# A change to a kernel

A Trainium2 kernel in raw Bass. Each change is traced through the code before it is run; then its result is given, and at the end why.

## The inputs

From the reference program:

~~~python
D_MODEL = 1024
BATCH = 1
SEQ = 1024
DEPTH = 2
DEC_BATCH = 1
DEC_SEQ = 32
PAST_LEN = 128
CHUNK = 64
N_EVEN = (DEPTH + 1) // 2
N_ODD = DEPTH // 2
PLE_DIM = 256
NORM_EPS = 1e-6
NEG_INF = -1e30
CONV_W = 4
A_WIDTH = D_MODEL // 2
A_BLOCKS = 8
A_BLK = A_WIDTH // A_BLOCKS
RG_C = 8.0
B_HEADS = 8
B_KV_HEADS = 2
B_HEAD_DIM = 64
B_GROUPS = B_HEADS // B_KV_HEADS
B_Q = B_HEADS * B_HEAD_DIM
B_KV = B_KV_HEADS * B_HEAD_DIM
WINDOW = 128
WIN_CHUNKS = WINDOW // CHUNK
L0_IN = 2 * A_WIDTH + B_Q + 2 * B_KV
L0_MIX = A_WIDTH + B_Q
C_WIDTH = D_MODEL
C_HEADS = 4
C_HEAD_DIM = C_WIDTH // C_HEADS
C_QK_BLK = 4
L1_IN = 3 * C_WIDTH + 2 * C_HEADS
D_FF = ((8 * D_MODEL + 3 * 256 - 1) // (3 * 256)) * 256
kernel_name = 'hybrid_streaming_rglru_swa_mlstm_step'
~~~

The reference program's inputs, by name, type and shape:

~~~text
x_prompt: float32 [1, 1024, 1024]
x_sample: float32 [1, 32, 1024]
cache_a_conv: float32 [1, 1, 3, 512]
state_a_h: float32 [1, 1, 512]
cache_b_k: float32 [1, 1, 128, 2, 64]
cache_b_v: float32 [1, 1, 128, 2, 64]
cache_c_conv: float32 [1, 1, 3, 1024]
state_c_C: float32 [1, 1, 4, 256, 256]
state_c_n: float32 [1, 1, 4, 256]
state_c_m: float32 [1, 1, 4]
p_prompt: float32 [2, 1, 1024, 256]
p_sample: float32 [2, 1, 32, 256]
norm_mix_g: float32 [2, 1024]
norm_ffn_g: float32 [2, 1024]
final_g: float32 [1024]
ab_w_in: float32 [1, 1024, 1792]
ab_conv_w: float32 [1, 4, 512]
ab_conv_b: float32 [1, 512]
ab_w_r: float32 [1, 8, 64, 64]
ab_b_r: float32 [1, 512]
ab_w_i: float32 [1, 8, 64, 64]
ab_b_i: float32 [1, 512]
ab_lambda: float32 [1, 512]
ab_sinks: float32 [1, 8]
ab_w_out: float32 [1, 1024, 1024]
c_w_in: float32 [1, 1024, 3080]
c_b_gate: float32 [1, 8]
c_conv_w: float32 [1, 4, 1024]
c_conv_b: float32 [1, 1024]
c_w_q: float32 [1, 256, 4, 4]
c_w_k: float32 [1, 256, 4, 4]
c_norm_g: float32 [1, 1024]
c_w_out: float32 [1, 1024, 1024]
ffn_w_in: float32 [2, 1024, 5632]
ffn_w_out: float32 [2, 2816, 1024]
ple_w_proj: float32 [2, 256, 1024]
ple_w_gate: float32 [2, 1024, 1024]
~~~

## The kernel

This version passes the check below. Parts that the changes do not touch are left out, as marked.

~~~python
from contextlib import ExitStack
import numpy as np
import concourse.bass as bass
from concourse import mybir
F32 = mybir.dt.float32
F32R = mybir.dt.float32r
ALU = mybir.AluOpType
ACT = mybir.ActivationFunctionType
AX = mybir.AxisListType
ds = bass.ds
P = 128
D = 1024
KT = D // P
TP, TS = 1024, 32
TOK = TP + TS
NT = 3
TW = TOK // NT
# ... lines 18 to 20 left out
AT = 4
# ... lines 22 to 28 left out
H = 4
# ... lines 30 to 38 left out
B0_FFN = B0_OUT + B_OUT0
B0_PLE = B0_FFN + B_FFN
B1_GATE = B0_PLE + B_PLE
# ... lines 42 to 45 left out
B1_FFN = B1_OUT + 8
B1_PLE = B1_FFN + B_FFN
NBLK = B1_PLE + B_PLE
NW = 4
NRAW = 2
# ... lines 51 to 57 left out
NVEC = (_at + 7) // 8 * 8
# ... lines 59 to 61 left out
        self.eng, self.sem, self.n = eng, sem, 0
# ... lines 63 to 70 left out
def build(nc, I, O):
    with ExitStack() as ctx:
# ... lines 73 to 75 left out
        def sem(name):
            return ctx.enter_context(nc.semaphore(name))
# ... lines 78 to 84 left out
        raw = at("raw", 0, [P, NRAW, KT * P])
        wh = at("wh", o_wh, [P, NW, KT, P], F32R)
# ... lines 87 to 98 left out
        ybuf = at("ybuf", m, [P, KT, TOK])
# ... lines 100 to 111 left out
        seeds = at("seeds", o_vecs + NVEC + 288, [P, 24])
# ... lines 113 to 144 left out
        cols = at("cols", c + 3712, [P, CH, 4, H])
        decay = at("decay", c + 3856, [P, CH, H])
# ... lines 147 to 150 left out
        vb = at("vb", c + 6580, [P, H, HC + 1])
        ob = at("ob", c + 7608, [P, H, HC])
        cs = at("cs", c + 8632, [P, H, 2, HC + 1])
        kw = at("kw", c + 10688, [P, KT, P])
        dw = at("dw", c + 11712, [P, H, P])
        sw = at("sw", c + 12224, [P, H, P])
        hb = at("hb", c + 12736, [P, H, HC])
# ... lines 158 to 160 left out
        iq = at("iq", m + 14784, [P, H, HC + 1])
# ... lines 162 to 166 left out
        xsave = nc.dram_tensor("xsave", [P, KT, TOK], F32, kind="Internal").ap()
        vod = nc.dram_tensor("vod", [CH, P, 2 * D], F32, kind="Internal").ap()
        raw_landed = [sem(f"raw_landed{i}") for i in range(NRAW)]
# ... lines 170 to 176 stand in the diff
        acc_free = sem("acc_free")
        init_done = sem("init_done")
        vec_in = sem("vec_in")
# ... lines 180 to 188 left out
        lam_exp = sem("lam_exp")
        sp_ready = sem("sp_ready")
# ... lines 191 to 195 left out
        cconv_sent = sem("cconv_sent")
        m_kept = sem("m_kept")
        m_sent = sem("m_sent")
        c_sent = sem("c_sent")
        y_sent = sem("y_sent")
        x_in = sem("x_in")
        xt_in = [sem(f"xt_in{i}") for i in range(NT)]
        sq_ready = sem("sq_ready")
        sq_added = sem("sq_added")
        ss_done = sem("ss_done")
        rt_ready = sem("rt_ready")
        rstd_ready = sem("rstd_ready")
        xt_ready = sem("xt_ready")
# ... lines 209 to 220 left out
        y_ready = sem("y_ready")
# ... lines 222 to 224 left out
        fill_free = sem("fill_free")
# ... lines 226 to 299 left out
        def tail_acc(phase, u):
            return DONE0[phase] + sum(tt < NT - 1 for _, tt in TAIL[phase][SKIP[phase]:u + 1])
        def tail_free(phase, u):
# ... lines 303 to 311 stand in the diff
            return DONE0["in0"] + sum(tt < NT - 1 for _, tt in IN0[:u + 1])
        def in0_read(p):
            return FREE0["in0"] + max(u for u, (q, _) in enumerate(IN0) if q == p) + 1
# ... lines 315 to 318 left out
        def q_filled(n):
            last = (q_cols(n)[0] + q_cols(n)[1] - 1) // TW
            return 4 * last
# ... lines 322 to 341 left out
        def hilo(pe, out, whi, wlo, mhi, mlo, first, last):
            pe.matmul(out, whi, mhi, start=first, stop=False)
            pe.matmul(out, whi, mlo, start=False, stop=False)
            return pe.matmul(out, wlo, mhi, start=False, stop=last)
        @block.sync
        def _(sp):
            for p, b in enumerate((0, 1, 2, 3, 4, 5, 10, 11, 12, 13, 6, 7, 8, 9)):
                sp.wait_ge(raw_free, p + 1)
                sp.dma_start(raw[:, p % NRAW, :], I["wstream"][b]).then_inc(raw_landed[p % NRAW], 16)
                if p == 3:
                    sp.dma_start(ua[:, :, 3 + TP:6 + TP], I["a_conv"]).then_inc(m0_in, 16)
                    sp.dma_start(lbd[:, :, :, :], I["lbd"]).then_inc(m0_in, 16)
                    sp.dma_start(ident[:, :], I["ident"]).then_inc(m0_in, 16)
                    sp.dma_start(kt[:, 9 * P:10 * P], I["kc"]).then_inc(m0_in, 16)
                    sp.dma_start(vtok[:, 9, :], I["vc"]).then_inc(m0_in, 16)
            for i in range(B_IN0 // NRAW, NBLK // NRAW):
# ... lines 358 to 363 stand in the diff
            pool.memset(seeds[:, 1:2], 0.0).then_inc(block_done, NW)
            pool.memset(seeds[:, 2:3], 0.0).then_inc(acc_free, 6)
            pool.memset(seeds[:, 3:4], 0.0).then_inc(down_added, DA)
            pool.memset(seeds[:, 4:5], 0.0).then_inc(silu_done, 2)
            for j, s_ in enumerate((rt_ready, rstd_ready, ss_done, xt_ready, xl_ready, cl_ready, num_read, cup_read,
                                    hb_ready, htr_done, ple_added)):
                pool.memset(seeds[:, 8 + j:9 + j], 0.0).then_inc(s_, 1)
            for j in range(2):
                pool.memset(seeds[:, 20 + j:21 + j], 0.0).then_inc(stage_out[j], 16)
            pool.memset(seeds[:, 6:7], 0.0).then_inc(zero_ready, 1)
            zero = seeds[:, 6:7].to_broadcast([P, KT * P])
            pool.wait_ge(zero_ready, 1)
            later = {B0_FFN + 2: XLN["ffn0"] + KT * NT, B1_FFN + 2: XLN["ffn1"] + KT * NT,
                     B1_GATE + 1: XLN["mix1"] + KT * 2, B1_GATE + 2: XLN["mix1"] + KT * NT}
            for b in range(NBLK):
                j, r = b % NW, b % NRAW
                pool.wait_ge(raw_landed[r], 16 * (b // NRAW + 1))
                pool.wait_ge(block_done, b + 1)
# ... lines 382 to 385 left out
                hi = wh[:, j, :, :].rearrange("p k c -> p (k c)")
                lo = wl[:, j, :, :].rearrange("p k c -> p (k c)")
                if b in ACT_HIGH:
                    pool.wait_ge(high_made, ACT_HIGH.index(b) + 1)
                else:
                    pool.tensor_tensor(hi, raw[:, r, :], zero, ALU.add).then_inc(hi_made, 1)
                    pool.wait_ge(hi_made, b + 1 - sum(a < b for a in ACT_HIGH))
                pool.tensor_tensor(lo, raw[:, r, :], hi.bitcast(F32), ALU.subtract).then_inc(raw_free, 1)
        def split_count(b):
            return b + 1 + NRAW
        def done_count(b):
            return b + 1 + NW
        @block.tensor
        def _(pe):
# ... lines 400 to 409 left out
            def tail_phase(phase, b0, ni, xl_at=None, last_chunk=None):
                for u, (j, tt) in enumerate(TAIL[phase]):
# ... lines 412 to 418 left out
                    pe.wait_ge(raw_free, split_count(b0 + j))
                    pe.wait_ge(acc_free, tail_free(phase, u) - 6)
# ... lines 421 to 427 left out
                    mm.then_inc(acc_done if tt < NT - 1 else block_done, 1)
# ... lines 429 to 431 left out
            def dense(slot, b, free, bank0, xl_at=None):
                pe.wait_ge(raw_free, split_count(b))
                for tt in range(NT):
                    pe.wait_ge(acc_free, free + tt + 1)
# ... lines 436 to 556 left out
            def ffn(layer, b0):
                xl_at = XLN[f"ffn{layer}"]
                c0 = FCH * layer
                def up(cx, b, slot0, first=False):
                    for f in range(2):
                        pe.wait_ge(raw_free, split_count(b + 2 * f + 1))
                        for tt in range(NT):
                            pair = 6 * cx + 3 * f + tt
                            if first and f == 0:
                                out = f"out{layer}"
                                last = max(u for u in range(18, 24) if tail_bank(out, u) in (2 * tt, 2 * tt + 1))
# ... lines 568 to 679 left out
            for half in range(2):
                for i in range(0, 2):
                    for pr in range(2):
# ... lines 683 to 686 left out
                        for j in range(CH):
# ... lines 688 to 690 left out
                            pe.wait_ge(acc_free, FREE0["vo1"] - 6 + 9 * pair + j + 1)
# ... lines 692 to 699 left out
                            else:
                                mm.then_inc(block_done, 2)
# ... lines 702 to 732 left out
            def chunk(n, last):
# ... lines 734 to 755 left out
                for h in (2, 3):
                    if n != 1:
                        across(h)
# ... lines 759 to 765 stand in the diff
                        pe.wait_ge(cup_read, 1 + 8 * n + u - 3)
                    pe.matmul(bank((0, 1, 4, 5)[u % 4], HC + 1), kw[:, u, :], vb[:, u // 2, :],
                              start=True, stop=True).then_inc(cup_done, 1)
            pe.wait_ge(acc_free, FREE0["vo1"] + 72)
# ... lines 770 to 781 left out
            ffn(1, B1_FFN)
# ... lines 783 to 785 left out
        def _(dve):
            step = Steps(dve, dve_step)
            def rstd_of(ni, tt):
                g = 3 * ni + tt
                dve.wait_ge(rt_ready, 1 + g + 1)
                dve.reciprocal(rstd[:, tt * TW:(tt + 1) * TW], rt[:, :]).then_inc(rstd_ready, 1)
            def low(ni, tt, k):
                sl = slice(tt * TW, (tt + 1) * TW)
# ... lines 794 to 799 left out
            def add_squares(ni, u):
                sums, sqb = tail_sums(ni)
                tt = TAIL[PHASE[ni]][u][1]
                sl = slice(tt * TW, (tt + 1) * TW)
# ... lines 804 to 806 left out
            def final(tt, k):
                sl = slice(tt * TW, (tt + 1) * TW)
                dve.wait_ge(rstd_ready, 1 + 3 * 4 + tt + 1)
                dve.scalar_tensor_tensor(ybuf[:, k, sl], x[:, k, sl], vec("g_fin", k), rstd[:, sl],
                                         ALU.mult, ALU.mult).then_inc(xt_ready, 1)
            def tail_phase(ni, add):
                skip = SKIP[PHASE[ni]]
# ... lines 814 to 823 stand in the diff
                    if ni < 4 and u >= 17:
                        for k in (0, 1):
# ... lines 826 to 836 stand in the diff
                        low(ni, 1, k)
                    for k in range(KT):
                        low(ni, 2, k)
# ... lines 840 to 846 stand in the diff
                        final(2, k)
            def unit_wait(tt, done, b):
                if tt < NT - 1:
                    dve.wait_ge(acc_done, done)
                else:
                    dve.wait_ge(block_done, done_count(b))
            def tail_unit_wait(phase, b0, u):
# ... lines 854 to 856 left out
                else:
                    dve.wait_ge(block_done, done_count(b0 + j))
            def out_phase(phase, b0, ni, layer):
                def add(u):
                    j, tt = TAIL[phase][u]
                    tail_unit_wait(phase, b0, u)
                    xs = x[:, j, tt * TW:(tt + 1) * TW]
                    dve.tensor_tensor(xs, bank(tail_bank(phase, u)), xs, ALU.add).then_inc(acc_free, 1)
# ... lines 865 to 871 left out
            def ffn(layer):
# ... lines 873 to 884 left out
                def hidden(cx, b, par):
                    def scale(v):
# ... lines 887 to 890 left out
                        else:
                            dve.wait_ge(block_done, done_count(b + 2 * f + 1))
# ... lines 893 to 905 left out
                def add(cx, b, rest=None):
                    for u in range(24):
# ... lines 908 to 912 left out
                        if u % 12 == 11:
                            dve.wait_ge(block_done, done_count(b + u // 12))
# ... lines 915 to 919 left out
                b0 = (B0_FFN, B1_FFN)[layer]
# ... lines 921 to 930 left out
            def ple(layer, b0):
# ... lines 932 to 939 left out
                dve.wait_ge(acc_free, free)
                ni = 2 + 2 * layer
                clear_sums(ni)
                def add(u):
# ... lines 944 to 946 left out
                    dve.tensor_tensor(prod[:, u % 2, :], sig[:, u % 2, :], pp[:, j, sl], ALU.mult).then_inc(acc_free, 1)
                    dve.wait_ge(acc_free, free + u + 1)
                    dve.tensor_tensor(x[:, j, sl], prod[:, u % 2, :], x[:, j, sl], ALU.add).then_inc(ple_added, 1)
                tail_phase(ni, add)
            def log1p(z, e, q, p):
                step(dve.tensor_scalar(z, e, 2.0, None, ALU.add))
                step(dve.reciprocal(z, z))
                step(dve.tensor_tensor(z, z, e, ALU.mult))
                step(dve.tensor_tensor(q, z, z, ALU.mult))
                step(dve.tensor_scalar(p, q, 1.0 / 19.0, None, ALU.mult))
                for d in range(17, 1, -2):
                    step(dve.scalar_tensor_tensor(p, p, 1.0 / d, q, ALU.add, ALU.mult))
                step(dve.scalar_tensor_tensor(p, p, 1.0, z, ALU.add, ALU.mult))
# ... lines 960 to 969 left out
            dve.scalar_tensor_tensor(ab, lam, -1.0, lam, ALU.mult, ALU.max).then_inc(lam_abs, 1)
# ... lines 971 to 979 left out
            def in0_out(u):
                p, tt = IN0[u]
                sl = slice(tt * TW, (tt + 1) * TW)
                if tt < NT - 1:
                    dve.wait_ge(acc_done, in0_done(u))
                else:
                    dve.wait_ge(block_done, done_count(B0_IN + p))
# ... lines 987 to 989 left out
                if p < 5:
                    dst, sample, off = (ua[:, p, :], 6 + TP, 3) if p < 4 else (kt[:, :], 10 * P, P)
                    if tt < NT - 1:
                        dve.tensor_tensor(dst[:, off + tt * TW:off + (tt + 1) * TW], src, r, ALU.mult).then_inc(acc_free, 1)
# ... lines 994 to 999 left out
                    dve.tensor_tensor(dst[:, sample:sample + TS], src[:, LAST:TW], r[:, LAST:TW], ALU.mult).then_inc(acc_free, 1)
                else:
                    dst = vt[:, sl] if p == 5 else ga[:, p - 6, sl] if p < 10 else qt0[:, p - 10, sl]
                    dve.tensor_tensor(dst, src, r, ALU.mult).then_inc(acc_free, 1)
# ... lines 1004 to 1006 left out
            for k in range(KT):
                low(0, 0, k)
# ... lines 1009 to 1014 stand in the diff
            outs(2, 3)
            for k in range(KT):
                low(0, 2, k)
            rstd_of(0, 1)
            input_sum(2)
            outs(4, 5, 6, 7)
            rstd_of(0, 2)
            dve.wait_ge(init_done, 2 + AT + 4)
            dve.wait_ge(m0_in, 16 * 5)
            outs(8)
            def conv(t):
                dve.wait_ge(acc_free, in0_read(t))
# ... lines 1027 to 1033 left out
                        step(ins)
                    else:
                        ins.then_inc(uc_ready, 1)
# ... lines 1037 to 1048 stand in the diff
                l1, l3 = lr1[t % 2], lr3[t % 2]
                dve.tensor_tensor(l3[:, :], l3[:, :], uc[t % 2][:, :], ALU.mult).then_inc(iu_done, 1)
                if t < AT - 1:
# ... lines 1052 to 1067 left out
            dve.wait_ge(h_ready, AT)
            outs(27)
            for t in range(AT):
# ... lines 1071 to 1074 left out
                dve.tensor_tensor(ga[:, t, TP:TOK], ua[:, t, SA:CA], ga[:, t, TP:TOK], ALU.mult).then_inc(y_ready, 1)
            step.wait()
            dve.wait_ge(y_ready, AT)
# ... lines 1078 to 1123 left out
            def y_low(tt):
                sl = slice(tt * TW, (tt + 1) * TW)
                dve.wait_ge(yh_ready, tt + 1)
                dve.tensor_tensor(xl[:, 0:4, sl], ga[:, :, sl], xh[:, 0:4, sl].bitcast(F32),
                                  ALU.subtract).then_inc(mix_low, 1)
# ... lines 1129 to 1132 left out
            def fill_add(f):
                j, tt = TAIL["out0"][f - 8]
                dve.wait_ge(fill_done, 4 + f - 8 + 1)
                if f == 8:
                    dve.wait_ge(x_in, 16)
                xs = x[:, j, tt * TW:(tt + 1) * TW]
                dve.tensor_tensor(xs, bank(7), xs, ALU.add).then_inc(fill_free, 1)
            def fill_out(f):
                j, tt = f % 4, 1 + f // 4
                sl = slice(tt * TW, (tt + 1) * TW)
                if tt < NT - 1:
                    dve.wait_ge(fill_done, f + 1)
                else:
                    dve.wait_ge(block_done, done_count(B0_IN + 10 + j))
                dve.tensor_tensor(qt0[:, j, sl], bank(7), rstd[:, sl], ALU.mult).then_inc(fill_free, 1)
# ... lines 1148 to 1150 left out
            for h in range(2 * NQ):
                if h % 2 == 0 and h // 2 - 1 in LOW_O:
# ... lines 1153 to 1157 left out
                for f in FILL.get(h - 1, ()):
                    if f < 8:
                        fill_out(f)
# ... lines 1161 to 1173 stand in the diff
            ffn(0)
            ple(0, B0_PLE)
            dve.wait_ge(x_saved, 16)
# ... lines 1177 to 1182 left out
            for tt in range(NT):
                unit_wait(tt, DONE0["g1"] + tt + 1, B1_GATE)
                sl = slice(tt * TW, (tt + 1) * TW)
                dve.wait_ge(rstd_ready, 1 + 3 * 2 + tt + 1)
                dve.tensor_tensor(gtmp[0:36, :], ps[0:36, (OFF["g1"] + tt) % 6, 0:TW], rstd[0:36, sl],
                                  ALU.mult).then_inc(acc_free, 1)
                dve.wait_ge(acc_free, FREE0["g1"] + tt + 1)
# ... lines 1190 to 1195 left out
            dve.wait_ge(acc_free, FREE0["g1"] + 3)
            dve.scalar_tensor_tensor(R[2], R[1], -1.0, R[1], ALU.mult, ALU.max).then_inc(fabs_ready, 1)
            dve.wait_ge(fexp_ready, 1)
            log1p(R[3], R[2], R[4], R[5])
# ... lines 1200 to 1221 left out
            dve.wait_ge(acc_free, FREE0["u1"] + 24)
# ... lines 1223 to 1285 left out
            def normalise(h):
                dve.tensor_scalar(hb[:, h, :], hb[:, h, :], st[:, 24 + 2 * h:25 + 2 * h], st[:, 44 + h:45 + h],
                                  ALU.subtract, ALU.mult).then_inc(hb_ready, 1)
# ... lines 1289 to 1291 left out
            def chunk(n, last, nxt):
# ... lines 1293 to 1301 left out
                numerator(1)
                if last is not None:
                    normalised(last)
# ... lines 1305 to 1315 stand in the diff
                                       cols[:, ds(TAKEN[n], 1), 2, :].rearrange("p a h -> p (a h)"), ALU.max))
                step(dve.reciprocal(st[:, 36:40], st[:, 32:36]))
                for u in range(4):
# ... lines 1319 to 1321 left out
                for h in range(H):
                    step.mark(dve.scalar_tensor_tensor(hb[:, h, :], iq[:, h, 0:HC], st[:, 36 + h:37 + h],
                                                       ob[:, h, :], ALU.mult, ALU.mult))
                if nxt is None:
                    for u in range(4, 8):
                        update(n, u)
                else:
                    update(n, 4)
                    update(n, 5)
                    if last is not None:
                        out_low(last)
# ... lines 1333 to 1335 left out
                for h in range(H):
                    step.mark(dve.bn_stats(st[:, 6 * h:6 * h + 6], hb[:, h, :]))
                step.wait()
                if nxt is not None:
                    decays(nxt)
                for h in range(H):
                    dve.bn_aggr(st[:, 24 + 2 * h:26 + 2 * h], st[:, 6 * h:6 * h + 6]).then_inc(var_ready, 1)
                if nxt is not None:
                    weigh(nxt)
                elif last is not None:
                    out_low(last)
# ... lines 1347 to 1355 left out
            for h in range(H):
                normalise(h)
# ... lines 1358 to 1363 left out
        def _(act):
            def squares(tt):
                act.wait_ge(xt_in[tt], 16)
                act.wait_ge(ss_done, 1 + tt)
                sl = slice(tt * TW, (tt + 1) * TW)
                for k in range(KT):
                    act.activation(sqx[:, (KT * tt + k) % 12, :], x[:, k, sl], ACT.Square).then_inc(sq_ready, 1)
            def root(ni, tt):
                g = 3 * ni + tt
                act.wait_ge(ss_done, 1 + g + 1)
                act.wait_ge(rstd_ready, 1 + g)
                act.activation(rt[:, :], bank(6 + tt % 2), ACT.Sqrt, bias=vec("eps"), scale=1.0 / D).then_inc(rt_ready, 1)
            def high(ni, tt, k):
                gname = ("g_mix0", "g_ffn0", "g_mix1", "g_ffn1")[ni]
                sl = slice(tt * TW, (tt + 1) * TW)
                act.activation(xh[:, k, sl], x[:, k, sl], ACT.Copy, scale=vec(gname, k)).then_inc(xh_ready, 1)
            def input_squares(tt):
                sl = slice(tt * TW, (tt + 1) * TW)
                for k in range(KT):
                    n = KT * tt + k
# ... lines 1384 to 1397 stand in the diff
                for k in range(KT):
                    high(0, 2, k)
                root(0, 1)
                input_squares(2)
                root(0, 2)
                act.dma_start(dist[:, :, :], I["dist"]).then_inc(dist_in, 16)
            def square(ni, u, sem, count):
                j, tt = TAIL[PHASE[ni]][u]
                sqb = tail_sums(ni)[1]
                act.wait_ge(sem, count)
# ... lines 1408 to 1418 stand in the diff
                if ni < 4:
                    if u >= 16:
                        for k in (0, 1):
                            high(ni, (u - 16) // 4, 2 * ((u - 16) % 4) + k)
                    if ni != 2 and u in (19, 23):
                        root(ni, (u - 19) // 4)
                    if u == 23:
                        for k in range(KT):
                            high(ni, 2, k)
# ... lines 1428 to 1442 stand in the diff
                        square(ni, u, fill_free, 8 + u + 1)
                    else:
                        square(ni, u, acc_free, tail_free(phase, u))
                    if u in (7, 8):
                        kk = u - 7
                        act.wait_ge(p_in, 16 * (layer + 1))
                        act.activation(ph[:, kk, :], praw[:, kk, :], ACT.Copy).then_inc(ph_ready, 1)
                    tail_norm(ni, u)
            def ffn(layer):
                c0 = FCH * layer
                def hidden(cx, b, par, outs):
                    if outs:
                        act.wait_ge(down_added, DA + 24 * (cx - 1))
                    def high(v):
                        f, tt = v // 3, v % 3
                        act.wait_ge(h32_ready, 6 * cx + v + 1)
                        act.activation(hh[:, par, f, tt * TW:(tt + 1) * TW], tmpb[:, v % 3, :],
                                       ACT.Copy).then_inc(hh_ready, 1)
# ... lines 1461 to 1466 left out
                b0 = (B0_FFN, B1_FFN)[layer]
                act.wait_ge(xl_ready, 1 + XLN[f"ffn{layer}"] + KT * NT)
                hidden(c0, b0, 0, False)
                for i in range(0, FCH // 2):
                    for j in range(2):
                        hidden(c0 + 1 + 2 * i + j, b0 + 4 + 12 * i + 6 * j, (j + 1) % 2, True)
            def ple(layer, b0):
                act.wait_ge(down_added, DA + 24 * FCH * (layer + 1))
                off = OFF[f"proj{layer}"]
                for tt in range(NT):
                    sl = slice(tt * TW, (tt + 1) * TW)
                    for k in range(KT):
                        act.activation(xh[:, k, sl], x[:, k, sl], ACT.Copy).then_inc(xh_ready, 1)
                    for mo in range(KT):
# ... lines 1481 to 1483 left out
                        else:
                            act.wait_ge(block_done, done_count(b0 + 1))
                        act.activation(pp[:, mo, sl], bank((u + off) % 6), ACT.Copy).then_inc(acc_free, 1)
                phase, ni = f"gate{layer}", 2 + 2 * layer
                for u, (j, tt) in enumerate(TAIL[phase]):
                    if tt < NT - 1:
                        act.wait_ge(acc_done, tail_acc(phase, u))
                    else:
                        act.wait_ge(block_done, done_count(b0 + 2 + j))
                    act.wait_ge(acc_free, FREE0[phase] + u - 1)
# ... lines 1494 to 1501 left out
            def unit_wait(tt, done, b):
                if tt < NT - 1:
                    act.wait_ge(acc_done, done)
                else:
                    act.wait_ge(block_done, done_count(b))
            def load_x(tt):
# ... lines 1508 to 1514 stand in the diff
            act.wait_ge(lam_abs, 1)
            act.activation(asmall[:, 0, :], asmall[:, 6, :], ACT.Exp, scale=-1.0).then_inc(lam_exp, 1)
            input_norm()
            def gelu(t):
                act.wait_ge(acc_free, in0_read(6 + t))
                act.activation(ga[:, t, :], ga[:, t, :], ACT.Gelu_apprx_tanh).then_inc(gelu_done, 1)
            def gates(t):
                act.activation(seeds[:, 7:8], seeds[:, 0:1], ACT.Sigmoid)
                if t >= 2:
                    act.wait_ge(h_ready, t - 1)
                for u in range(6):
                    act.wait_ge(gate_done, 6 * t + u + 1)
                    dst, b = ((lr1, "b_r"), (lr3, "b_i"))[u // 3]
                    sl = slice((u % 3) * 353, (u % 3 + 1) * 353)
# ... lines 1529 to 1536 left out
            def root_of_a(t):
                act.wait_ge(et_ready, 2 * t + 2)
                act.wait_ge(iu_done, t + 1)
                act.activation(uc[t % 2][:, :], lr1[t % 2][:, :], ACT.Sqrt, scale=4.0).then_inc(sq4_ready, 1)
            def values(j):
                act.wait_ge(vtr_done, j + 1)
                if j < 2:
                    act.activation(vtok[:, 4 * j + 1:4 * j + 5, :].rearrange("p a d -> p (a d)"), ps[:, 6 + j, :],
                                   ACT.Copy).then_inc(v_ready, 1)
                else:
                    act.activation(vtok[0:TS, 10, :], ps[0:TS, 6, 0:P], ACT.Copy).then_inc(v_ready, 1)
            gates(0)
            act.wait_ge(sp_ready, 2)
            powers_of_a(0)
            root_of_a(0)
            act.wait_ge(aconv_kept, AT)
            act.dma_start(O["a_conv_o"], atail[:, :, :, :].rearrange("p t a j -> p t (a j)")).then_inc(aconv_sent, 16)
            gates(1)
            powers_of_a(1)
# ... lines 1556 to 1568 stand in the diff
            for t in range(AT):
                gelu(t)
            act.wait_ge(h_ready, AT)
            act.activation(asmall[:, 2, :], ua[:, :, TP - 1], ACT.Copy).then_inc(ah_kept, 1)
            act.activation(asmall[:, 3, :], ua[:, :, CA - 1], ACT.Copy).then_inc(ah_kept, 1)
            act.wait_ge(ah_kept, 2)
            act.dma_start(O["a_h_o"], asmall[:, 2:4, :]).then_inc(ah_sent, 16)
# ... lines 1576 to 1583 left out
            def copy_p(h):
# ... lines 1585 to 1589 left out
                if w == P:
                    act.activation(pts[:, :, :].rearrange("p a q -> p (a q)"), src, ACT.Copy).then_inc(pt_out, 1)
                else:
                    act.activation(pts[:, :, 0:w], src.rearrange("p (a q) -> p a q", q=P)[:, :, 0:w],
                                   ACT.Copy).then_inc(pt_out, 1)
            def out_high(n):
# ... lines 1596 to 1598 left out
                dst = xh[:, 4:8, col:col + w] if n in LOW_O else qt0[:, :, col:col + w]
                act.activation(dst, src, ACT.Copy).then_inc(oh_ready, 1)
            def y_high(tt):
                sl = slice(tt * TW, (tt + 1) * TW)
                act.activation(xh[:, 0:4, sl], ga[:, :, sl], ACT.Copy).then_inc(yh_ready, 1)
            exps(0)
            for h in range(2 * NQ):
# ... lines 1606 to 1622 stand in the diff
                    act.wait_ge(s_done, 2 * NQ)
                    act.wait_ge(mix_low, LOW_O012)
                    act.dma_start(x[:, 4:8, :], I["xT"][:, 4:8, :]).then_inc(x_in, 16)
            out_high(NQ - 1)
            act.wait_ge(mix_low, LOW_O[NQ - 1])
            act.dma_start(praw[:, :, :], I["pT"][0]).then_inc(p_in, 16)
# ... lines 1629 to 1631 left out
            act.dma_start(cbd[:, :, :, :], I["cbd"]).then_inc(c_in, 16)
            act.dma_start(sel[:, :, :], I["sel"]).then_inc(c_in, 16)
            act.dma_start(cmask[:, :], I["cmask"]).then_inc(c_in, 16)
            act.wait_ge(x_saved, 16)
            act.wait_ge(xl_ready, 1 + XLN["mix1"] + KT * NT)
            act.dma_start(uu[:, :, 3 + TP:6 + TP], I["c_conv"]).then_inc(c_in, 16)
            act.wait_ge(c_in, 64)
            act.wait_ge(pads_ready, 3)
            def u_out(n, j):
                for tt in range(NT):
# ... lines 1642 to 1644 left out
                    if tt < NT - 1:
                        act.activation(dst[:, 3 + tt * TW:3 + (tt + 1) * TW], src, ACT.Copy).then_inc(acc_free, 1)
                    else:
                        act.activation(dst[:, 3 + tt * TW:3 + TP], src[:, 0:LAST], ACT.Copy)
                        act.activation(dst[:, 6 + TP:6 + TOK], src[:, LAST:TW], ACT.Copy).then_inc(acc_free, 1)
            def row_exps():
                act.wait_ge(rows_log, 1)
                act.activation(rsmall[:, 60:62], rows[:, 3, TP - 1:TOK:TS], ACT.Copy).then_inc(m_kept, 1)
                act.wait_ge(m_kept, 1)
                act.dma_start(O["m_o"], rsmall[:, 60:62]).then_inc(m_sent, 16)
# ... lines 1655 to 1663 left out
            act.wait_ge(acc_free, FREE0["u1"] + 24)
            act.activation(seeds[:, 5:6], seeds[:, 0:1], ACT.Copy).then_inc(block_done, 1)
            row_exps()
            act.wait_ge(cols_done, 1)
            act.activation(cols[:, :, :, :].rearrange("p c q h -> p (c q h)"), ps[:, 6, 0:CH * 4 * H],
                           ACT.Copy).then_inc(cols_out, 1)
            act.activation(decay[:, :, :].rearrange("p c h -> p h c"),
                           ps[:, 6, 256:256 + CH * H].rearrange("p (h c) -> p h c", h=H), ACT.Copy).then_inc(cols_out, 1)
            by_token = ps[:, 6, 320:320 + 4 * CH].rearrange("p (c q) -> p c q", q=4)
            act.activation(rcol[:, 0:CH - 1], by_token[:, 0:CH - 1, 0], ACT.Copy).then_inc(cols_out, 1)
            act.activation(rcol[0:TS, CH - 1:CH], by_token[0:TS, CH - 1, 0:1], ACT.Copy).then_inc(cols_out, 1)
            act.wait_ge(cols_out, 4)
            act.dma_start(cs[:, :, :, :], I["c0"]).then_inc(c0_in, 16)
            act.wait_ge(ctail_ready, 2)
            act.dma_start(O["c_conv_o"], ctail[:, :, :, :].rearrange("p t a j -> p t (a j)")).then_inc(cconv_sent, 16)
# ... lines 1679 to 1682 left out
            def vo_out(pair, pr, it, func, j):
# ... lines 1684 to 1686 left out
                else:
                    act.wait_ge(block_done, done_count(B1_VO + 2 * pair + 1))
                act.wait_ge(stage_out[u % 2], 16 + 16 * (CH * it + u // 2))
                act.activation(stage[:, u % 2, :], ps[:, (u + OFF["vo1"]) % 6, 0:2 * P], func,
                               scale=rcol[:, j:j + 1]).then_inc(acc_free, 1)
                act.wait_ge(acc_free, FREE0["vo1"] + CH * pair + j + 1)
# ... lines 1693 to 1700 left out
            def load_v(n):
                act.dma_start(vb[:, :, 0:HC], vod[TAKEN[n], :, 0:D].rearrange("p (h e) -> p h e", h=H)).then_inc(v_in, 16)
            def load_o(n):
                act.dma_start(ob[:, :, :], vod[TAKEN[n], :, D:2 * D].rearrange("p (h e) -> p h e", h=H)).then_inc(o_in, 16)
            def keys_queries(n):
                for w, (dst, sc, b0) in enumerate(((ck, HC ** -0.5, 2), (cq, 1.0, 6))):
                    act.wait_ge(qk_done, 2 * n + w + 1)
                    act.activation(dst[:, :, :].rearrange("p a t -> p (a t)"),
                                   ps[:, b0:b0 + 2, :].rearrange("p b t -> p (b t)"),
                                   ACT.Copy, scale=sc).then_inc(qk_out, 1)
# ... lines 1711 to 1729 left out
            def deviation(n):
                act.wait_ge(var_ready, 4 * n + 4)
                act.activation(st[:, 40:44], st[:, 25:32:2], ACT.Sqrt, bias=vec("eps")).then_inc(sd_ready, 1)
            def chunk(n, last, nxt):
# ... lines 1734 to 1741 left out
                if last is not None:
                    out_high(last)
                if nxt is not None:
# ... lines 1745 to 1749 left out
                    if n == 0:
                        act.dma_start(O["c_o"][1], cs[:, :, :, :]).then_inc(c_sent, 16)
                    act.activation(seeds[:, 7:8], seeds[:, 0:1], ACT.Exp)
# ... lines 1753 to 1758 left out
            act.wait_ge(acc_free, FREE0["vo1"] + 72)
# ... lines 1760 to 1770 left out
            act.dma_start(O["c_o"][0], cs[:, :, :, :]).then_inc(c_sent, 16)
            act.wait_ge(cl_ready, 1 + 2 * CH)
            act.wait_ge(c_sent, 32)
            act.dma_start(praw[:, :, :], I["pT"][1]).then_inc(p_in, 16)
# ... lines 1775 to 1781 stand in the diff
    return v.reshape(-1, P).T
def blocks(w):
    n = w.shape[1] // P
# ... lines 1785 to 1795 left out
_OUT = {"yT": (P, KT, TOK), "a_conv_o": (P, AT, 6), "a_h_o": (P, 2, AT), "k_o": (P, P + TS), "v_o": (P, P + TS),
        "c_conv_o": (P, KT, 6), "c_o": (2, P, H, 2, HC + 1), "m_o": (H, 2)}
def kernel(x_prompt, x_sample, cache_a_conv, state_a_h, cache_b_k, cache_b_v, cache_c_conv, state_c_C, state_c_n,
# ... lines 1799 to 1808 left out
    a["xT"] = feature_major(x_prompt, x_sample)
# ... lines 1810 to 1848 left out
    put("lam", tiles(ab_lambda[0]))
# ... lines 1850 to 1899 left out
~~~

## The check

Each version is built for the chip and then run in the instruction-level simulator with its race detector on. The run must end, and the outputs must be finite and agree with the reference within bounds. A version can fail by a data race, a semaphore race, a deadlock, NaN or inf, wrong values, a read of memory that it has not written, or a refusal by the build. The simulator fills memory that was never written with NaN and refuses most reads of bytes that still belong to an earlier tile.

## Change 1, to the kernel above

~~~diff
--- before.py
+++ after.py
@@ -170,7 +170,7 @@
         raw_free = sem("raw_free")
         hi_made = sem("hi_made")
         high_made = sem("high_made")
-        ACT_HIGH = [b for b0 in (B0_FFN, B1_GATE, B1_FFN) for b in (b0, b0 + 1)]
+        ACT_HIGH = [1, 2, 3] + [b for b0 in (B0_FFN, B1_GATE, B1_FFN) for b in (b0, b0 + 1)]
         zero_ready = sem("zero_ready")
         block_done = sem("block_done")
         acc_done = sem("acc_done")
@@ -303,9 +303,10 @@
             return FREE0[phase] + u - SKIP[phase] + 1
         def tail_bank(phase, u):
             return (OFF[phase] + u - SKIP[phase]) % 6
-        FILL = {0: (3,), 2: (4,), 3: (5,), 4: (6,), 6: (7,), 9: (8,), 10: (9,), 11: (10,), 12: (11,),
-                13: (12,), 14: (13,), 16: (14,), 17: (15,)}
-        LOW_Y, LOW_O012, LOW_O = (1, 2, 4), 5, {3: 3, 4: 6, 5: 7, 6: 8, 7: 9, 8: 10}
+        FILL = {0: (3,), 1: (4,), 2: (5,), 3: (6,), 4: (7,), 8: (8,), 9: (9,), 10: (10,), 11: (11,),
+                13: (12,), 14: (13,), 15: (14,), 16: (15,)}
+        LOW_Y, LOW_O012, LOW_O = (1, 2, 3), 4, {3: 5, 4: 6, 5: 7, 6: 8, 7: 9, 8: 10}
+        Y_AT = {1: 0, 2: 1, 5: 2}
         IN0 = ([(p, tt) for tt in range(NT) for p in range(4)] + [(p, tt) for p in range(4, 10) for tt in range(NT)]
                + [(p, 0) for p in range(10, 14)])
         def in0_done(u):
@@ -358,6 +359,12 @@
                 for j in range(NRAW):
                     sp.wait_ge(raw_free, NRAW * i + j + 1)
                     sp.dma_start(raw[:, j, :], I["wstream"][NRAW * i + j]).then_inc(raw_landed[j], 16)
+            for tt in range(NT):
+                sl = slice(tt * TW, (tt + 1) * TW)
+                for k in range(0, KT, 4):
+                    sp.wait_ge(xt_ready, 1 + KT * tt + k + 4)
+                    sp.dma_start(O["yT"][:, k:k + 4, sl], ybuf[:, k:k + 4, sl]).then_inc(y_sent, 16)
+            sp.wait_ge(y_sent, 16 * NT * 2)
         @block.gpsimd
         def _(pool):
             pool.memset(seeds[:, 0:1], 0.0).then_inc(raw_free, NRAW)
@@ -759,7 +766,7 @@
                     within(h)
                 pe.wait_ge(kw_ready, 4 * n + 4)
                 for u in range(8):
-                    if u == 4 and last is not None:
+                    if u == 2 and last is not None:
                         pe.wait_ge(num_read, 1 + 4 * n + 3)
                         transpose_h(last)
                     if u >= 4:
@@ -814,10 +821,6 @@
                 for u in range(max(skip - 1, 0)):
                     add_squares(ni, u)
                 for u in range(skip, 24):
-                    if ni == 4 and u == 23:
-                        rstd_of(4, 1)
-                        for k in range(3):
-                            final(1, k)
                     add(u)
                     if u >= 1:
                         add_squares(ni, u - 1)
@@ -826,11 +829,14 @@
                             low(ni, (u - 17) // 4, 2 * ((u - 17) % 4) + k)
                         if u == 20 and ni != 2:
                             rstd_of(ni, 0)
-                    if ni == 4 and u == 19:
-                        rstd_of(4, 0)
-                    if ni == 4 and 20 <= u < 23:
-                        for k in range(3 * (u - 20), min(3 * (u - 19), KT)):
+                    if ni == 4 and u in (17, 21):
+                        rstd_of(4, (u - 17) // 4)
+                    if ni == 4 and 18 <= u < 21:
+                        for k in range(3 * (u - 18), min(3 * (u - 17), KT)):
                             final(0, k)
+                    if ni == 4 and u == 22:
+                        for k in range(4):
+                            final(1, k)
                 add_squares(ni, 23)
                 if ni < 4:
                     for k in (6, 7):
@@ -840,7 +846,7 @@
                     for tt in range(0 if ni == 2 else 1, NT):
                         rstd_of(ni, tt)
                 else:
-                    for k in range(3, KT):
+                    for k in range(4, KT):
                         final(1, k)
                     rstd_of(4, 2)
                     for k in range(KT):
@@ -1009,6 +1015,12 @@
             input_sum(0)
             for k in range(KT):
                 low(0, 1, k)
+            dve.wait_ge(lam_exp, 1)
+            log1p(z_, e_, q_, p_)
+            step(dve.tensor_scalar(mx, lam, -1.0, 0.0, ALU.mult, ALU.max))
+            step(dve.scalar_tensor_tensor(mx, p_, 2.0, mx, ALU.mult, ALU.add))
+            dve.tensor_scalar(sp4, mx, 4.0, None, ALU.mult).then_inc(sp_ready, 1)
+            dve.tensor_scalar(sp8, mx, -8.0, None, ALU.mult).then_inc(sp_ready, 1)
             rstd_of(0, 0)
             outs(0, 1)
             input_sum(1)
@@ -1037,12 +1049,6 @@
             between = (((12,), (13,), (14,)), ((15,), (16,), (17,)), ((18,), (19, 20), (21,)), ((22,), (23, 24), (25, 26)))
             conv(0)
             outs(9, 10, 11)
-            dve.wait_ge(lam_exp, 1)
-            log1p(z_, e_, q_, p_)
-            step(dve.tensor_scalar(mx, lam, -1.0, 0.0, ALU.mult, ALU.max))
-            step(dve.scalar_tensor_tensor(mx, p_, 2.0, mx, ALU.mult, ALU.add))
-            dve.tensor_scalar(sp4, mx, 4.0, None, ALU.mult).then_inc(sp_ready, 1)
-            dve.tensor_scalar(sp8, mx, -8.0, None, ALU.mult).then_inc(sp_ready, 1)
             for t in range(AT):
                 dve.wait_ge(uc_ready, t + 1)
                 dve.wait_ge(gate_out, 6 * t + 6)
@@ -1161,13 +1167,10 @@
                     else:
                         fill_add(f)
                 after(h)
+                if h in Y_AT:
+                    y_low(Y_AT[h])
                 if h == 7:
-                    y_low(0)
-                    y_low(1)
-                if h == 8:
-                    y_low(2)
                     first_out_low()
-            fill_add(15)
             out_low(NQ - 1)
             dve.wait_ge(x_in, 16 * 2)
             out_phase("out0", B0_OUT, 1, 0)
@@ -1305,11 +1308,9 @@
                     normalise(0)
                 numerator(2)
                 if last is not None:
-                    normalise(1)
-                    normalise(2)
+                    for h in range(1, H):
+                        normalise(h)
                 numerator(3)
-                if last is not None:
-                    normalise(3)
                 dve.wait_ge(num_read, 1 + 4 * n + 4)
                 step(dve.scalar_tensor_tensor(st[:, 32:36], iq[:, :, HC], -1.0, iq[:, :, HC], ALU.mult, ALU.max))
                 step(dve.tensor_tensor(st[:, 32:36], st[:, 32:36],
@@ -1384,14 +1385,23 @@
                     if n >= 12:
                         act.wait_ge(in_added, (KT - 1) * ((n - 12) // KT) + max((n - 12) % KT, 1))
                     act.activation(sqx[:, n % 12, :], x[:, k, sl], ACT.Square).then_inc(sq_ready, 1)
+            def weight_high(b):
+                act.wait_ge(raw_landed[b % NRAW], 16 * (b // NRAW + 1))
+                act.wait_ge(block_done, b + 1)
+                act.activation(wh[:, b % NW, :, :].rearrange("p k c -> p (k c)"), raw[:, b % NRAW, :],
+                               ACT.Copy).then_inc(high_made, 1)
             def input_norm():
-                act.wait_ge(xt_in[0], 16)
+                weight_high(1)
                 for k in range(KT):
+                    if k % 4 == 0:
+                        act.wait_ge(xt_in[0], 16 * (k // 4 + 1))
                     high(0, 0, k)
                 input_squares(0)
+                weight_high(2)
                 act.wait_ge(xt_in[1], 16)
                 for k in range(KT):
                     high(0, 1, k)
+                weight_high(3)
                 root(0, 0)
                 input_squares(1)
                 act.wait_ge(xt_in[2], 16)
@@ -1408,11 +1418,6 @@
                 if u >= 2:
                     act.wait_ge(sq_added, sums_at(ni, u - 2))
                 act.activation(sqb[:, u % 2, :], x[:, j, tt * TW:(tt + 1) * TW], ACT.Square).then_inc(sq_ready, 1)
-            def weight_high(b):
-                act.wait_ge(raw_landed[b % NRAW], 16 * (b // NRAW + 1))
-                act.wait_ge(block_done, b + 1)
-                act.activation(wh[:, b % NW, :, :].rearrange("p k c -> p (k c)"), raw[:, b % NRAW, :],
-                               ACT.Copy).then_inc(high_made, 1)
             def tail_norm(ni, u):
                 if ni < 4 and u in (20, 21):
                     weight_high((B0_FFN, B1_GATE, B1_FFN)[ni - 1] + u - 20)
@@ -1428,15 +1433,11 @@
                         for tt in range(0 if ni == 2 else 2, NT):
                             root(ni, tt)
                     return
-                if u == 18 or u == 22:
-                    root(4, (u - 18) // 4)
+                if u in (16, 20):
+                    root(4, (u - 16) // 4)
                 if u == 23:
-                    for tt in range(NT):
-                        if tt == 2:
-                            root(4, 2)
-                        act.wait_ge(xt_ready, 1 + KT * (tt + 1))
-                        sl = slice(tt * TW, (tt + 1) * TW)
-                        act.dma_start(O["yT"][:, :, sl], ybuf[:, :, sl]).then_inc(y_sent, 16)
+                    act.activation(seeds[:, 7:8], seeds[:, 0:1], ACT.Sqrt)
+                    root(4, 2)
             def out_phase(phase, ni, layer):
                 for u in range(24):
                     if u < SKIP[phase]:
@@ -1508,7 +1509,8 @@
                 sl = slice(tt * TW, (tt + 1) * TW)
                 act.dma_start(x[:, :, sl], I["xT"][:, :, sl]).then_inc(xt_in[tt], 16)
             act.dma_start(vecs[:, :], I["vecs"]).then_inc(vec_in, 16)
-            load_x(0)
+            for k in (0, 4):
+                act.dma_start(x[:, k:k + 4, 0:TW], I["xT"][:, k:k + 4, 0:TW]).then_inc(xt_in[0], 16)
             act.dma_start(ones[:, :], I["ones"]).then_inc(const_in, 16)
             load_x(1)
             load_x(2)
@@ -1556,13 +1558,13 @@
             root_of_a(1)
             gates(2)
             powers_of_a(2)
+            act.wait_ge(acc_free, in0_read(5))
+            for j in range(3):
+                values(j)
             root_of_a(2)
-            act.wait_ge(acc_free, in0_read(5))
             act.dma_start(O["k_o"][:, 0:P], kt[:, TP:TP + P]).then_inc(kv_sent, 16)
             act.dma_start(O["k_o"][:, P:P + TS], kt[:, 10 * P:10 * P + TS]).then_inc(kv_sent, 16)
             act.dma_start(O["v_o"], vt[:, TOK - P - TS:TOK]).then_inc(kv_sent, 16)
-            for j in range(3):
-                values(j)
             gates(3)
             powers_of_a(3)
             root_of_a(3)
@@ -1606,17 +1608,17 @@
                 if h % 2 == 0 and h >= 2:
                     out_high(h // 2 - 1)
                 copy_p(h)
-                if h == 9:
+                if h == 7:
                     act.wait_ge(mix_low, LOW_Y[2])
                     act.dma_start(x[:, 0:4, :], I["xT"][:, 0:4, :]).then_inc(x_in, 16)
                 if h + 1 < 2 * NQ:
                     exps(h + 1)
+                if h in Y_AT:
+                    act.wait_ge(y_ready, AT)
+                    if Y_AT[h] > 0:
+                        act.wait_ge(fill_free, 4 * Y_AT[h])
+                    y_high(Y_AT[h])
                 if h == 7:
-                    act.wait_ge(y_ready, AT)
-                    y_high(0)
-                    y_high(1)
-                if h == 8:
-                    y_high(2)
                     act.wait_ge(oh_ready, 3)
                     act.activation(xh[:, 4:8, 0:3 * P], qt0[:, :, 0:3 * P], ACT.Copy).then_inc(yh_ready, 1)
                 if h == 16:
@@ -1775,7 +1777,6 @@
             out_phase("out1", 3, 1)
             ffn(1)
             ple(1, B1_PLE)
-            act.wait_ge(y_sent, 16 * NT)
             for s_, n_ in ((aconv_sent, 16), (kv_sent, 48), (ah_sent, 16), (cconv_sent, 16), (m_sent, 16)):
                 act.wait_ge(s_, n_)
 def tiles(v):
~~~

### Trace

1. Hunks in order.
- `ACT_HIGH` gains blocks 1, 2, 3 (`wh`, `high_made`, `hi_made`).
- `FILL`, `LOW_Y`, `LOW_O012`, `LOW_O` are renumbered and `Y_AT` is new (`mix_low`, `fill_free`, bank 7).
- SP gains the six `yT` stores in halves and the wait on `y_sent`.
- PE calls `transpose_h(last)` at u == 2.
- DVE tail for `ni == 4`: `rstd_of` at 17 and 21, `final` at 18..20 and 22.
- DVE `log1p` block moves ahead of `rstd_of(0, 0)` (`sp_ready`).
- DVE `y_low` follows `Y_AT`; `fill_add(15)` moves into `FILL`.
- `normalise(3)` moves before `numerator(3)`.
- ACT `input_norm` gains three `weight_high` calls and a split wait on `xt_in[0]`; the definition moves up.
- ACT roots for `ni == 4` move to 16 and 20; its `yT` stores go.
- `load_x(0)` becomes two DMAs on `xt_in[0]`.
- `values(j)` moves before `root_of_a(2)`.
- The ACT reload of `x[:, 0:4]` moves to h == 7; `y_high` follows `Y_AT`; ACT's final `y_sent` wait goes.

2. Does the ACT high half for blocks 1..3 line up with Pool? Block 0: Pool waits `hi_made` >= 1. Block 1: `high_made` >= index 0 + 1 = 1; then the low half and `raw_free`. Blocks 2 and 3 want 2 and 3. Block 4 wants `hi_made` >= 4 + 1 - 3 = 2, and blocks 0 and 4 give exactly 2. ACT increments 1, 2, 3 in program order. `block_done` starts at `NW` = 4, and the ACT waits are 2, 3, 4. The counts agree.

3. Can `raw_landed` mislead ACT there? `weight_high(2)` waits `raw_landed[0]` >= 32. The DMA of p == 2 waits `raw_free` >= 3, the seed 2 plus block 0. The next DMA into slot 0, p == 4, waits 5, so block 2's low half must be done, and that waits for ACT's `high_made`. Only one DMA per slot semaphore is in flight. The new users are ordered.

4. Does ACT hang on them? `weight_high(1)` needs only p == 1, gated by the seed. `weight_high(2)` needs block 0 split by Pool alone. `weight_high(3)` needs block 1, whose high half ACT has already written. `input_squares(0)` has n < 8, so no `in_added` wait. The chain is acyclic.

5. The split load. The printed lines are `for k in (0, 4): act.dma_start(x[:, k:k + 4, 0:TW], ...).then_inc(xt_in[0], 16)`, back to back with no wait between. They write chunks 0..3 and 4..7 of columns 0..351, and each adds 16 to the same semaphore. The readers: `if k % 4 == 0: act.wait_ge(xt_in[0], 16 * (k // 4 + 1))`, so k = 0 waits 16 and k = 4 waits 32. Which DMA meets the 16?

6. Both DMAs are issued before that wait, so the value 16 can come from the first, from the second, or from engine increments of both. The Trainium skill's DMA page says that completion is not FIFO per issuing engine, and that two in-flight DMAs sharing a semaphore let an earlier wait pass before the first has landed. Is there anything else that orders them? Between the issue and the wait ACT does `ones`, `load_x(1)`, `load_x(2)`, waits such as `lam_abs`, and the `Exp`; then `weight_high(1)` waits `raw_landed[1]`, another transfer's semaphore. None of the printed waits concerns the first half. Then `high(0, 0, 0)` reads `x[:, 0, 0:TW]`. The wait for 32 at k = 4 is sound, but comes after four reads. So the wait at 16 is one that different increments can meet, with a read of `x[:, 0:4]` behind it.

7. Is the same shape present in sound form elsewhere? `m0_in` is waited for at 16 * 5, the total; `c_in` at 64, the total. `raw_landed`, `stage_out` and `xt_in` have one semaphore per buffer. `x_in` is waited for at 16 while a second DMA exists, but that one is issued at h == 16, after `s_done` >= `2 * NQ`; the fill chain on bank 7 appears to place `fill_add(8)` before it, with PE's lines left out. Only the new `xt_in[0]` wait has both increments plainly outstanding.

8. The fill and y schedule. `mix_low`: `y_low(0)` at h = 1, `y_low(1)` at 2, `y_low(2)` at 5, `first_out_low` at 7 make 1, 2, 3, 4. `out_low(3)` at h = 8 makes 5. These match `LOW_Y` = (1, 2, 3), `LOW_O012` = 4 and `LOW_O[3]` = 5. ACT's `yh_ready` order is the same: 1, 2, 3, then the copy as 4.

9. `y_high(1)` at h = 2 waits `fill_free` >= 4. Fill 3 is read by DVE at h = 1 through `FILL[0]`. `y_high(2)` at h = 5 waits 8; `fill_out(7)` is run at h = 5 before `y_low(2)`. No cycle in that. `fill_add(15)` comes from `FILL[16]` at h = 17, the last trip, so all of 8..15 are still done. The reload of `x[:, 0:4]` at h = 7 waits `mix_low` >= 3, reached at h = 5.

10. Last layer tail. DVE runs `rstd_of(4, 0)` at u = 17 after ACT's root at 16, and `rstd_of(4, 1)` at 21 after the root at 20; `root(4, 1)` waits for DVE's first reciprocal, already issued. `final(0)` covers k = 0..2, 3..5, 6..7; `final(1)` covers 0..3 and then 4..7. `xt_ready` steps match SP's 1 + 8 tt + k + 4. PE's placement of the sums is in left-out lines. SP's last wait, 16 * 3 * 2 = 96, matches six stores.

11. The rest. `lam_exp` is issued by ACT before `input_norm()`, so the earlier DVE wait is met. `values(j)` waits `vtr_done` and in0_read(5) is unit 17, read in `between` for t = 1, ahead of gates(3). `normalise(3)` before `numerator(3)` only raises `hb_ready` sooner, and PE's `transpose_h` at u == 2 waits `num_read` for three; its banks stand in left-out lines, so nothing is claimed.

12. Weighing. The one fault found is the wait at 16 on `xt_in[0]` with two unordered DMAs outstanding on it, met at the start of the run on every schedule, independent of data. It is first a semaphore race; the possible stale read of `x[:, 0:4]` is its consequence. The forecast is that the race detector reports the semaphore.

Verdict before the run: it fails with a semaphore race (chance of passing: 14 in 100).

### Result

The version failed with a semaphore race.

~~~text
SemaphoreRace: Activation (I-25479) waits for semaphore $133 xt_in0 >= 16, which can be met by Activation (I-25468) (incremented it to 16) and also by Activation (I-25469) (incremented it to 32): on hardware the wait may pass after either.
~~~

## Trying a fix

Step 6 found it: I-25468 and I-25469 are the two half loads, and the wait `xt_in0 >= 16` is the k = 0 trip. Each half needs its own counter; a single wait for 32 would also be sound, but would give up the early start on chunks 0..3.

~~~diff
--- before.py
+++ after.py
@@ -200,5 +200,5 @@
         y_sent = sem("y_sent")
         x_in = sem("x_in")
-        xt_in = [sem(f"xt_in{i}") for i in range(NT)]
+        xt_in = [sem(f"xt_in{i}") for i in range(NT + 1)]
         sq_ready = sem("sq_ready")
         sq_added = sem("sq_added")
@@ -1395,5 +1395,5 @@
                 for k in range(KT):
                     if k % 4 == 0:
-                        act.wait_ge(xt_in[0], 16 * (k // 4 + 1))
+                        act.wait_ge(xt_in[NT * (k // 4)], 16)
                     high(0, 0, k)
                 input_squares(0)
@@ -1511,5 +1511,5 @@
             act.dma_start(vecs[:, :], I["vecs"]).then_inc(vec_in, 16)
             for k in (0, 4):
-                act.dma_start(x[:, k:k + 4, 0:TW], I["xT"][:, k:k + 4, 0:TW]).then_inc(xt_in[0], 16)
+                act.dma_start(x[:, k:k + 4, 0:TW], I["xT"][:, k:k + 4, 0:TW]).then_inc(xt_in[NT * (k // 4)], 16)
             act.dma_start(ones[:, :], I["ones"]).then_inc(const_in, 16)
             load_x(1)
~~~

Chunks 0..3 now count on `xt_in[0]` and chunks 4..7 on `xt_in[3]`, so each wait for 16 has one DMA that can meet it. The patch takes one more semaphore. A left-out reader that takes `xt_in[0]` alone as the whole tile would race. The earlier message may also have hidden a fault in the moved roots, `transpose_h` or `values`, whose PE side is left out; a pass is more likely than not. Chance of passing: 73 in 100.

The patched version passed the check.

The pass confirms that the shared counter was the fault, and the patch cures it: each half load now has its own semaphore, with no added order. It gives up only one more semaphore. A wait for 32 before the loop would also do, at the price of the early start on chunks 0..3. The forecast's doubts about the moved roots, `transpose_h` and `values` rested on left-out PE lines. The patched version was not run on a chip.

## Why change 1 failed

The deciding rule is in the Trainium skill's DMA page: completion is not FIFO per issuing engine, so while both DMAs are in flight on one semaphore, a part's count does not tell which has landed. By that page a chip could read stale `x[:, 0:4, 0:TW]` in `high(0, 0, k)` for k = 0..3; not run on a chip. Before the change, `load_x(0)` was one DMA with one wait for 16.

The trace in hindsight. The forecast before the run was right, by the real cause. Steps 5 and 6 decided it, and both hold. In step 6 the phrase "engine increments of both" means partial increments from the SDMA engines of the two DMAs, which the DMA page supports. Steps 7, 10 and 11 leaned on left-out PE lines for the fill chain, the tail sums and the banks of `transpose_h`. The patched version passes with every other hunk of change 1 in place, which settles those doubts, and the fill, tail and Pool counts, for the simulator only; no run tested a hunk alone.

To carry over. When several DMAs add to one semaphore and a wait counts only some of them, check that each DMA it does not count is ordered after that wait, or after the completion of those it counts. Where neither holds, give each DMA that is waited for alone its own semaphore, or wait for the total.
